# A change to a kernel

A Trainium2 kernel in Tile for eight cores. Each change is traced through the code before it is run; then its result is given, and at the end why.

## The inputs

From the reference program:

~~~python
D_MODEL = 1024
BATCH = 1
SEQ = 256
DEPTH = 1
CHUNK = 64
EPS = 1e-6
GDN_HEADS = 8
GDN_DK = 128
GDN_DV = 128
GDN_QK = GDN_HEADS * GDN_DK
GDN_V = GDN_HEADS * GDN_DV
CONV_W = 4
RWKV_HEAD = 64
RWKV_WIDTH = D_MODEL
RWKV_HEADS = RWKV_WIDTH // RWKV_HEAD
DECAY_LORA = 64
AAA_LORA = 64
GATE_LORA = 128
RWKV_GN_EPS = 64e-5
GDN_QKV_COLS = 2 * GDN_QK + GDN_V
RWKV_COLS = 3 * RWKV_WIDTH + DECAY_LORA + AAA_LORA + GATE_LORA
IN_WIDTHS = (GDN_QKV_COLS, GDN_V, GDN_HEADS, GDN_HEADS, RWKV_COLS, D_MODEL, D_MODEL)
N_IN_COLS = GDN_QKV_COLS + GDN_V + 2 * GDN_HEADS + RWKV_COLS + 2 * D_MODEL
N_EXPERTS = 32
TOP_K = 4
D_FF = D_MODEL
SWIGLU_ALPHA = 1.702
SWIGLU_LIMIT = 7.0
MOE_BLOCK = 128
kernel_name = "hybrid_gdn_rwkv7_moe_block"
~~~

The reference program's inputs, by name, type and shape, before any split over the cores:

~~~text
x: bfloat16 [1, 256, 1024]
norm_mix: bfloat16 [1, 1024]
w_in: bfloat16 [1, 1024, 9488]
gdn_conv: bfloat16 [1, 4, 3072]
gdn_A_log: bfloat16 [1, 8]
gdn_dt_bias: bfloat16 [1, 8]
gdn_norm: bfloat16 [1, 128]
rwkv_mu: bfloat16 [1, 3328]
rwkv_w0: bfloat16 [1, 1024]
rwkv_w2: bfloat16 [1, 64, 1024]
rwkv_a0: bfloat16 [1, 1024]
rwkv_a2: bfloat16 [1, 64, 1024]
rwkv_g2: bfloat16 [1, 128, 1024]
rwkv_k_k: bfloat16 [1, 1024]
rwkv_k_a: bfloat16 [1, 1024]
rwkv_r_k: bfloat16 [1, 16, 64]
rwkv_ln_w: bfloat16 [1, 1024]
rwkv_ln_b: bfloat16 [1, 1024]
proj_a: bfloat16 [1, 1024, 1024]
proj_b: bfloat16 [1, 1024, 1024]
w_out: bfloat16 [1, 1024, 1024]
norm_ffn: bfloat16 [1, 1024]
router_w: bfloat16 [1, 1024, 32]
router_b: bfloat16 [1, 32]
w_gate_up: bfloat16 [1, 32, 1024, 2048]
b_gate_up: bfloat16 [1, 32, 2048]
w_down: bfloat16 [1, 32, 1024, 1024]
b_down: bfloat16 [1, 32, 1024]
norm_final: bfloat16 [1024]
~~~

## The kernel

This version passes the check below. Parts that the changes do not touch are left out, as marked.

~~~python
import numpy as np
import ml_dtypes
from concourse import mybir
import concourse.bass as bass
AF = mybir.ActivationFunctionType
ALU = mybir.AluOpType
AX = mybir.AxisListType
bf = mybir.dt.bfloat16
f32 = mybir.dt.float32
E8 = ("core_a", "core_b", "hbm")
P = 128
LAM = float(np.exp(-0.5))
CAP = 64
GROUP = [list(range(8))]
def input_shard_spec():
    last = (None, E8)
    return {
        "gdn_A_log": last, "gdn_dt_bias": last,
        "rwkv_w0": last, "rwkv_a0": last, "rwkv_k_k": last, "rwkv_k_a": last,
        "rwkv_ln_w": last, "rwkv_ln_b": last,
        "rwkv_r_k": (None, E8, None),
        "rwkv_w2": (None, None, E8), "rwkv_a2": (None, None, E8), "rwkv_g2": (None, None, E8),
# ... lines 23 to 27 left out
def _consts():
    i = np.arange(P)
    ident = np.eye(P)
    blk64 = (i[:, None] // 64 == i[None, :] // 64) * 1.0
# ... lines 32 to 41 left out
    iota = np.tile(np.arange(P)[None, :], (P, 1)) * 1.0
# ... lines 43 to 48 left out
def dbg(name, ap):
    pass
def kernel(tc, ins, outs):
    nc = tc.nc
    V, A, G, PE, SP = nc.vector, nc.scalar, nc.gpsimd, nc.tensor, nc.sync
# ... lines 54 to 67 left out
    ):
        def bank(dtype=f32):
            n = 512 if dtype == f32 else 1024
            return psp.tile([P, n], dtype, tag="ps", name="ps")
        gt = {}
        dt_ = {}
        def load_g(e, pool):
            t = pool.tile([P, 8, 2048], bf, tag=f"g{e}", name=f"g{e}")
            for m in range(8):
                SP.dma_start(out=t[:, :, m * 256:(m + 1) * 256],
                             in_=wg[0, e][:, m * 256:(m + 1) * 256].rearrange("(k p) f -> p k f", p=P))
            gt[e] = t
        def load_d(e, pool, tag):
            t = pool.tile([P, 8, 1024], bf, tag=tag, name=f"d{e}")
            for k in range(0, 8, 2):
                SP.dma_start(out=t[:, k:k + 2, :],
                             in_=wd[0, e][k * P:(k + 2) * P].rearrange("(k p) f -> p k f", p=P))
            dt_[e] = t
        cpb = per.tile([P, 3 * P], bf, name="cpb")
        cpf = per.tile([P, 3 * P], f32, name="cpf")
        identb, triB, onesB = cpb[:, 0:P], cpb[:, P:2 * P], cpb[:, 2 * P:3 * P]
        identf, blk4, iota = cpf[:, 0:P], cpf[:, P:2 * P], cpf[:, 2 * P:3 * P]
        prm = per.tile([P, 64], f32, name="prm")
        bgu = per.tile([P, 2, 32], f32, name="bgu")
        own = per.tile([P, 1], f32, name="own")
        nfin = per.tile([P, 256], bf, name="nfin")
        rbB = per.tile([P, 32], bf, name="rbB")
        bd = per.tile([4, 1024], bf, name="bd")
        eps6 = per.tile([P, 1], f32, name="eps6")
        epsg = per.tile([P, 1], f32, name="epsg")
        qsc = per.tile([P, 1], f32, name="qsc")
        V.memset(eps6[:], 1e-6)
        V.memset(epsg[:], 64e-5)
        V.memset(qsc[:], float(-0.5 * np.log(128.0)))
        xsel = per.tile([P, 8, 4 * CAP], bf, name="xsel")
        SgT = per.tile([P, 2, 2, P], bf, name="SgT")
        GT = per.tile([4, 2, P], bf, name="GT")
        yacc = per.tile([P, 2, 1024], bf, name="yacc")
        mix_cm = tc.sbuf_pool(name="mix", bufs=1)
        mix = mix_cm.__enter__()
        def T(shape, dtype=f32, name="t", tag=None):
            return mix.tile(shape, dtype, name=name, tag=tag or name)
        win = T([P, 8, 1424], bf, "win")
        x_sb = T([P, 2, 1024], bf, "x_sb", "big4a")
        for tt in range(2):
# ... lines 113 to 117 left out
        A.dma_start(out=rows[25:33], in_=ins["norm_mix"][0].rearrange("(r c) -> r c", c=P))
        SP.dma_start(out=rows[0:3], in_=mu[0:3072].rearrange("(r c) -> r c", c=1024)[:, bass.ds(spid * P, P)])
        A.dma_start(out=rows[3:5], in_=mu[3072:3328].rearrange("(r c) -> r c", c=P))
        win_v = ins["w_in"][0].rearrange("(k p) c -> p k c", p=P)
        A.dma_start(out=win[:, :, 0:256], in_=win_v[:, :, 7184:7440])
        for r, nm in ((5, "rwkv_w0"), (6, "rwkv_a0"), (7, "rwkv_k_k"), (8, "rwkv_k_a"), (10, "rwkv_ln_w"),
                      (11, "rwkv_ln_b"), (24, "gdn_norm")):
            A.dma_start(out=rows[r:r + 1], in_=ins[nm][:, :])
        A.dma_start(out=rows[9:10], in_=ins["rwkv_r_k"][0].rearrange("h n -> (h n)").unsqueeze(0))
# ... lines 127 to 129 left out
        A.dma_start(out=rows[33:41], in_=ins["norm_ffn"][0].rearrange("(r c) -> r c", c=P))
# ... lines 131 to 134 left out
        A.dma_start(out=win[:, :, 1408:1424], in_=win_v[:, :, 4096:4112])
        cmb = T([P, 12 * P], bf, "cmb")
        A.dma_start(out=cmb[:], in_=d_mb[:])
        blk64 = cmb[:, 0:P]
# ... lines 139 to 141 left out
        A.dma_start(out=tri_f[:], in_=d_mf[:])
        wa2 = T([P, 2, P], bf, "wa2")
        V.memset(wa2[:], 0.0)
        A.dma_start(out=wa2[0:64, 0], in_=ins["rwkv_w2"][0])
        A.dma_start(out=wa2[64:128, 1], in_=ins["rwkv_a2"][0])
        g2 = T([P, P], bf, "g2")
        A.dma_start(out=g2[:], in_=ins["rwkv_g2"][0])
        alog = T([P, 2], bf, "alog")
        A.dma_start(out=alog[:, 0:1], in_=ins["gdn_A_log"].partition_broadcast(P) if False else ins["gdn_A_log"][0:1, 0:1].to_broadcast([P, 1]))
        A.dma_start(out=alog[:, 1:2], in_=ins["gdn_dt_bias"][0:1, 0:1].to_broadcast([P, 1]))
# ... lines 152 to 164 left out
        for tt in range(2):
# ... lines 166 to 168 left out
        SP.dma_start(out=bgr[:], in_=ins["b_gate_up"][0].rearrange("e (m c) -> (e m) c", c=256))
        load_g(0, wres)
        load_d(0, wres, "d03")
        tp = bank(bf)
        PE.transpose(tp[:, 0:42], rows[:], identb[0:42, 0:42])
        V.tensor_copy(out=prm[:, 0:42], in_=tp[:, 0:42])
        V.tensor_scalar(out=prm[:, 42:47], in0=prm[:, 0:5], scalar1=-1.0, scalar2=1.0, op0=ALU.mult, op1=ALU.add)
        V.tensor_scalar(out=prm[:, 47:49], in0=prm[:, 5:7], scalar1=-1.0, scalar2=None, op0=ALU.mult)
        V.tensor_scalar(out=prm[:, 49:50], in0=prm[:, 8:9], scalar1=-1.0, scalar2=1.0, op0=ALU.mult, op1=ALU.add)
# ... lines 178 to 180 left out
        V.tensor_copy(out=bgu[:].rearrange("p h m -> p (h m)"), in_=tpb[:, 0:64])
        def col(i):
            return prm[:, i:i + 1]
        ss = T([P, 2], f32, "ss")
        junk = T([P, 1024], bf, "junk")
        A.activation(out=junk[:], in_=x_sb[:, 0], func=AF.Square, accum_out=ss[:, 0:1])
        A.activation(out=junk[:], in_=x_sb[:, 1], func=AF.Square, accum_out=ss[:, 1:2])
        rstd = T([P, 2], f32, "rstd")
        A.activation(out=rstd[:], in_=ss[:], func=AF.Ln, scale=1.0 / 1024, bias=eps6[:])
        A.activation(out=rstd[:], in_=rstd[:], func=AF.Exp, scale=-0.5)
        xs = T([P, 2, 1024], bf, "xs", "big4b")
        hT = T([P, 8, 256], bf, "hT", "hT")
        for tt in range(2):
            V.tensor_scalar(out=xs[:, tt], in0=x_sb[:, tt], scalar1=rstd[:, tt:tt + 1], scalar2=None, op0=ALU.mult)
            pst = bank(bf)
            for k in range(8):
                PE.transpose(pst[:, k * P:(k + 1) * P], xs[:, tt, k * P:(k + 1) * P], identb)
            for hh in range(2):
                V.tensor_tensor(out=hT[:, hh * 4:hh * 4 + 4, tt * P:(tt + 1) * P],
                                in0=pst[:, hh * 512:(hh + 1) * 512].rearrange("p (k c) -> p k c", c=P),
                                in1=prm[:, 25 + hh * 4:29 + hh * 4].unsqueeze(2).to_broadcast([P, 4, P]), op=ALU.mult)
        def inproj(c0):
            ps = bank()
            for k in range(8):
                PE.matmul(ps[:, 0:256], win[:, k, c0:c0 + P], hT[:, k, :], start=(k == 0), stop=(k == 7))
            return ps[:, 0:256]
        def sigm(dst, src, bias=None, scale=-1.0, eng=None):
            kw = {} if bias is None else {"bias": bias}
            A.activation(out=dst, in_=src, func=AF.Exp, scale=scale, **kw)
            V.tensor_scalar(out=dst, in0=dst, scalar1=1.0, scalar2=None, op0=ALU.add)
            V.reciprocal(out=dst, in_=dst)
        shA = T([P, 5, 257], f32, "shA")
        V.memset(shA[:, :, 0:1], 0.0)
        def mix_shift(ps, i, dst):
            A.activation(out=shA[:, i, 1:257], in_=ps, func=AF.Copy, scale=col(i))
            V.scalar_tensor_tensor(out=dst, in0=ps, scalar=col(42 + i), in1=shA[:, i, 0:256], op0=ALU.mult, op1=ALU.add)
        ps = inproj(0)
        wa = T([P, 256], f32, "wa")
        mix_shift(ps, 3, wa[:])
        lo = T([P, 256], bf, "lo")
        tw = T([64, 256], f32, "tw")
        sigm(tw[:], wa[0:64], scale=-2.0)
        V.tensor_scalar(out=lo[0:64], in0=tw[:], scalar1=2.0, scalar2=-1.0, op0=ALU.mult, op1=ALU.add)
        V.tensor_copy(out=lo[64:128], in_=wa[64:128])
        ps = inproj(128)
        xg = T([P, 256], f32, "xg")
        mix_shift(ps, 4, xg[:])
        sigm(xg[:], xg[:])
        sxg = T([P, 256], bf, "sxg")
        V.tensor_copy(out=sxg[:], in_=xg[:])
        rkv = []
        for i, nm in enumerate(("rT", "kraw", "vT")):
# ... lines 233 to 236 left out
        rT, kraw, vT = rkv
        ps = bank()
# ... lines 239 to 241 left out
        ps = bank()
        PE.matmul(ps[:, 0:256], wa2[:, 1], lo[:], start=True, stop=True)
        aa = T([P, 256], f32, "aa")
        sigm(aa[:], ps[:, 0:256], bias=col(48))
        ps = bank()
        PE.matmul(ps[:, 0:256], g2[:], sxg[:], start=True, stop=True)
        gg = T([P, 256], f32, "gg")
        A.copy(out=gg[:], in_=ps[:, 0:256])
        onesf = T([P, P], f32, "onesf")
        V.memset(onesf[:], 1.0)
        cs = T([P, 2, 129], f32, "cs")
# ... lines 253 to 255 left out
        bpn = T([P, 6], f32, "bpn")
# ... lines 257 to 260 left out
            V.tensor_scalar(out=bpn[:, 2 + c:3 + c], in0=cs[:, c, 64:65], scalar1=-LAM, scalar2=None, op0=ALU.mult)
            A.activation(out=Ep[:, c], in_=cs[:, c], func=AF.Exp, scale=-LAM, bias=bpn[:, c:c + 1])
            A.activation(out=En[:, c], in_=cs[:, c, 1:129], func=AF.Exp, scale=LAM, bias=bpn[:, 2 + c:3 + c])
        V.tensor_tensor(out=bpn[:, 4:5], in0=cs[:, 0, 64:65], in1=cs[:, 1, 64:65], op=ALU.subtract)
        V.tensor_tensor(out=bpn[:, 5:6], in0=bpn[:, 4:5], in1=cs[:, 0, 128:129], op=ALU.subtract)
        sc1 = T([P, 1], f32, "sc1")
        A.activation(out=sc1[:], in_=bpn[:, 5:6], func=AF.Exp, scale=LAM)
        kkr = T([P, 256], f32, "kkr")
        V.tensor_scalar(out=kkr[:], in0=kraw[:], scalar1=col(7), scalar2=None, op0=ALU.mult)
        sq = T([P, 256], bf, "sq")
        A.activation(out=sq[:], in_=kkr[:], func=AF.Square)
        ps = bank()
        PE.matmul(ps[:, 0:256], blk64, sq[:], start=True, stop=True)
        rs = T([P, 256], f32, "rs")
        A.activation(out=rs[:], in_=ps[:, 0:256], func=AF.Ln, bias=eps6[:])
        A.activation(out=rs[:], in_=rs[:], func=AF.Exp, scale=-0.5)
        V.tensor_tensor(out=kkr[:], in0=kkr[:], in1=rs[:], op=ALU.mult)
        kp = T([P, 256], f32, "kp")
        V.tensor_scalar(out=kp[:], in0=aa[:], scalar1=col(8), scalar2=col(49), op0=ALU.mult, op1=ALU.add)
        V.tensor_tensor(out=kp[:], in0=kp[:], in1=kraw[:], op=ALU.mult)
        V.tensor_tensor(out=aa[:], in0=aa[:], in1=kkr[:], op=ALU.mult)
        ar = T([P, 2, 2, P], bf, "ar")
        bT = T([P, 2, P], bf, "bT")
        kT_ = T([P, 2, P], bf, "kT_")
        def c2(t):
            return t[:].rearrange("p (c t) -> p c t", c=2)
        V.tensor_tensor(out=ar[:, :, 0], in0=c2(kkr), in1=Ep[:, :, 0:128], op=ALU.mult)
        V.tensor_tensor(out=ar[:, :, 1], in0=c2(rT), in1=Ep[:, :, 1:129], op=ALU.mult)
        V.tensor_tensor(out=bT[:], in0=c2(aa), in1=En[:], op=ALU.mult)
        V.tensor_tensor(out=kT_[:], in0=c2(kp), in1=En[:], op=ALU.mult)
        rk = T([P, 256], f32, "rk")
        V.tensor_tensor(out=rk[:], in0=rT[:], in1=kp[:], op=ALU.mult)
        rkb = T([P, 256], bf, "rkb")
        V.tensor_scalar(out=rkb[:], in0=rk[:], scalar1=col(9), scalar2=None, op0=ALU.mult)
        ps = bank()
        PE.matmul(ps[:, 0:256], blk64, rkb[:], start=True, stop=True)
        bon = T([P, 256], f32, "bon")
        V.tensor_tensor(out=bon[:], in0=ps[:, 0:256], in1=vT[:], op=ALU.mult)
        vTb = T([P, 256], bf, "vTb")
        G.tensor_copy(out=vTb[:], in_=vT[:])
        diag = T([P, 12, P], bf, "diag")
        for n in range(12):
            G.tensor_scalar(out=diag[:, n], in0=identb, scalar1=col(12 + n), scalar2=None, op0=ALU.mult)
        pad = T([P, 3, 259], bf, "pad")
        G.memset(pad[:, :, 0:3], 0.0)
        qkv = []
        for n in range(3):
# ... lines 308 to 314 left out
            if n < 2:
# ... lines 316 to 323 left out
                    A.activation(out=rsn[:], in_=rsn[:], func=AF.Exp, scale=-0.5, bias=qsc[:])
                else:
                    A.activation(out=rsn[:], in_=rsn[:], func=AF.Exp, scale=-0.5)
                t = T([P, 2, P], bf, f"qk{n}")
                V.tensor_tensor(out=t[:].rearrange("p c t -> p (c t)"), in0=sg[:], in1=rsn[:], op=ALU.mult)
            else:
                t = T([P, 2, P], bf, "gv")
                V.tensor_tensor(out=t[:].rearrange("p c t -> p (c t)"), in0=sg[:], in1=ps2[:, 0:256], op=ALU.mult)
            qkv.append(t)
        qT, kT, gvT = qkv
        ps = bank()
        for tt in range(2):
# ... lines 336 to 339 left out
        V.tensor_copy(out=ab[:].rearrange("p t c -> p (t c)"), in_=ps[:, 0:32])
        beta = T([P, 2], f32, "beta")
        araw = T([P, 2], f32, "araw")
        V.tensor_copy(out=beta[:], in_=ab[:, :, bass.ds(vpid, 1)].rearrange("p t o -> p (t o)"))
        V.tensor_copy(out=araw[:], in_=ab[:, :, bass.ds(vpid + 8, 1)].rearrange("p t o -> p (t o)"))
        sigm(beta[:], beta[:])
        alf = T([P, 2], f32, "alf")
        V.tensor_copy(out=alf[:], in_=alog[:])
        nA = T([P, 1], f32, "nA")
        A.activation(out=nA[:], in_=alf[:, 0:1], func=AF.Exp)
        V.tensor_scalar(out=araw[:], in0=araw[:], scalar1=alf[:, 1:2], scalar2=None, op0=ALU.add)
        sp_ = T([P, 2], f32, "sp_")
        A.activation(out=sp_[:], in_=araw[:], func=AF.Abs)
        A.activation(out=sp_[:], in_=sp_[:], func=AF.Exp, scale=-1.0)
        A.activation(out=sp_[:], in_=sp_[:], func=AF.Ln, bias=1.0)
        V.scalar_tensor_tensor(out=sp_[:], in0=araw[:], scalar=0.0, in1=sp_[:], op0=ALU.max, op1=ALU.add)
        gl_ = T([P, 2], f32, "gl_")
        V.tensor_scalar(out=gl_[:], in0=sp_[:], scalar1=nA[:], scalar2=-1.0, op0=ALU.mult, op1=ALU.mult)
# ... lines 358 to 364 left out
        V.tensor_copy(out=gc[:], in_=psg[:, 256:258])
        DT = T([P, 2, P], f32, "DT")
        DL = T([P, 2, P], f32, "DL")
# ... lines 368 to 372 left out
        A.activation(out=DT[:], in_=DT[:], func=AF.Exp)
        A.activation(out=DL[:], in_=DL[:], func=AF.Exp, scale=-1.0)
        egr = T([P, P], f32, "egr")
        A.activation(out=egr[:], in_=psg[:, P:2 * P], func=AF.Exp)
        kdc = T([P, 1], f32, "kdc")
        kds = T([P, 1], f32, "kds")
        V.tensor_copy(out=kdc[:], in_=psg[:, 127:128])
        A.activation(out=kds[:], in_=gc[:, 0:1], func=AF.Exp, scale=-1.0, bias=kdc[:])
        kbs = T([P, 1], f32, "kbs")
        A.activation(out=kbs[:], in_=gc[:, 1:2], func=AF.Exp)
        V.tensor_tensor(out=kbs[:], in0=kbs[:], in1=beta[:, 1:2], op=ALU.mult)
        for c in range(2):
            G.tensor_tensor(out=DT[:, c], in0=DT[:, c], in1=rwmask[:, 2 * P:3 * P], op=ALU.mult)
            G.tensor_tensor(out=DL[:, c], in0=DL[:, c], in1=rwmask[:, 0:P], op=ALU.mult)
        qdT = T([P, P], bf, "qdT")
        V.tensor_tensor(out=qdT[:], in0=qT[:, 1], in1=egr[:], op=ALU.mult)
        gates3 = []
        for n in range(3):
# ... lines 391 to 394 left out
                V.tensor_tensor(out=sg[:], in0=sg[:], in1=ps, op=ALU.mult)
            gates3.append(sg)
        sz, sga, sgb = gates3
        Mg = T([P, 2, P], bf, "Mg")
        atT = T([P, 2, P], bf, "atT")
        for c in range(2):
            ps = bank()
            PE.matmul(ps[:, 0:P], kT[:, c], kT[:, c], start=True, stop=True)
            PE.matmul(ps[:, P:2 * P], kT[:, c], qT[:, c], start=True, stop=True)
            V.scalar_tensor_tensor(out=Mg[:, c], in0=ps[:, 0:P], scalar=beta[:, c:c + 1], in1=DL[:, c],
                                   op0=ALU.mult, op1=ALU.mult)
            V.tensor_tensor(out=atT[:, c], in0=ps[:, P:2 * P], in1=DT[:, c], op=ALU.mult)
        RM = T([P, 4, 4, P], bf, "RM")
        for c in range(2):
            for h in range(2):
                s = 2 * c + h
# ... lines 411 to 413 left out
                PE.matmul(ps[:, P:3 * P], kT_[hs_, c], ar[hs_, c].rearrange("p a t -> p (a t)"), start=True, stop=True)
                PE.matmul(ps[:, 3 * P:4 * P], bT[hs_, c], ar[hs_, c, 1], start=True, stop=True)
                V.tensor_tensor(out=RM[:, s].rearrange("p a t -> p (a t)"), in0=ps[:], in1=rwmask, op=ALU.mult)
        ktok0 = T([P, P], bf, "ktok0")
        ktok1 = T([P, P], bf, "ktok1")
        bvt = T([P, 2, P], bf, "bvt")
        ps = bank(bf)
        PE.transpose(ps[:, 0:P], kT[:, 0], identb)
        PE.transpose(ps[:, P:2 * P], kT[:, 1], identb)
        PE.transpose(ps[:, 2 * P:3 * P], gvT[:, 0], identb)
        PE.transpose(ps[:, 3 * P:4 * P], gvT[:, 1], identb)
        V.tensor_scalar(out=ktok0[:], in0=ps[:, 0:P], scalar1=kds[:], scalar2=None, op0=ALU.mult)
        V.tensor_scalar(out=ktok1[:], in0=ps[:, P:2 * P], scalar1=kbs[:], scalar2=None, op0=ALU.mult)
        for c in range(2):
            V.tensor_scalar(out=bvt[:, c], in0=ps[:, (2 + c) * P:(3 + c) * P], scalar1=beta[:, c:c + 1], scalar2=None,
                            op0=ALU.mult)
        rtok = T([P, 5, P], bf, "rtok")
        ps = bank(bf)
        for n, src in enumerate((vTb[:, 0:P], vTb[:, P:2 * P], kT_[:, 0], ar[:, 1, 0], bT[:, 0])):
            PE.transpose(ps[:, n * P:(n + 1) * P], src, identb)
        A.copy(out=rtok[:, 0:4].rearrange("p a t -> p (a t)"), in_=ps[:, 0:512])
        A.activation(out=rtok[:, 4], in_=ps[:, 512:640], func=AF.Copy, scale=-1.0)
        AV = T([P, 4, 64], bf, "AV")
        ps = bank()
        for s in range(4):
            c, h = s // 2, s % 2
            PE.matmul(ps[:, s * 64:(s + 1) * 64], RM[:, s, 1], rtok[:, c, h * 64:(h + 1) * 64], start=True, stop=True)
        A.copy(out=AV[:].rearrange("p s v -> p (s v)"), in_=ps[:, 0:256])
        def solve(Ms, nm):
            n = len(Ms)
            nb = (2 * n + 3) // 4
            X = Y = [identb] * n
            for li in range(7):
                last = li == 6
                mk = lev[:, li * P:(li + 1) * P]
                R = mix.tile([P, n, P], bf, name=f"R{nm}", tag=f"R{nm}", bufs=2)
                ps = bank()
                for s in range(n):
                    PE.matmul(ps[:, s * P:(s + 1) * P], Ms[s], Y[s], start=True, stop=True)
                V.tensor_tensor(out=R[:], in0=ps[:, 0:n * P].rearrange("p (s t) -> p s t", t=P),
                                in1=mk.unsqueeze(1).to_broadcast([P, n, P]), op=ALU.mult)
                XY = mix.tile([P, 2, n, P], bf, name=f"Y{nm}", tag=f"Y{nm}", bufs=2)
                psy = bank()
                for s in range(n):
                    PE.matmul(psy[:, s * P:(s + 1) * P], identb, Y[s], start=True, stop=False)
                    PE.matmul(psy[:, s * P:(s + 1) * P], X[s], R[:, s], start=False, stop=True)
                A.copy(out=XY[:, 0].rearrange("p s t -> p (s t)"), in_=psy[:, 0:n * P])
                if not last:
                    psx = bank()
                    for s in range(n):
                        PE.matmul(psx[:, s * P:(s + 1) * P], identb, X[s], start=True, stop=False)
                        PE.matmul(psx[:, s * P:(s + 1) * P], R[:, s], X[s], start=False, stop=True)
                    V.tensor_copy(out=XY[:, 1].rearrange("p s t -> p (s t)"), in_=psx[:, 0:n * P])
                Y = [XY[:, 0, s] for s in range(n)]
                X = [XY[:, 1, s] for s in range(n)]
            return Y
        YG = solve([Mg[:, 0], Mg[:, 1]], "g")
        YR = solve([RM[:, s, 0] for s in range(4)], "r")
        po = bank()
        ps = bank()
        PE.matmul(ps[:, 0:P], YG[0], bvt[:, 0], start=True, stop=True)
        PE.matmul(ps[:, P:2 * P], ktok1[:], YG[1], start=True, stop=True)
        vn0 = T([P, P], bf, "vn0")
        V.tensor_copy(out=vn0[:], in_=ps[:, 0:P])
        wT = T([P, P], bf, "wT")
        A.activation(out=wT[:], in_=ps[:, P:2 * P], func=AF.Copy, scale=-1.0)
        PE.matmul(po[:, 0:P], atT[:, 0], vn0[:], start=True, stop=True)
        ps = bank()
        PE.matmul(ps[:, 0:P], ktok0[:], vn0[:], start=True, stop=True)
        S1 = T([P, P], bf, "S1")
        V.tensor_copy(out=S1[:], in_=ps[:, 0:P])
        ps = bank()
        PE.matmul(ps[:, 0:P], YG[1], bvt[:, 1], start=True, stop=False)
        PE.matmul(ps[:, 0:P], wT[:], S1[:], start=False, stop=True)
        vn1 = T([P, P], bf, "vn1")
        V.tensor_copy(out=vn1[:], in_=ps[:, 0:P])
        PE.matmul(po[:, P:2 * P], qdT[:], S1[:], start=True, stop=False)
        PE.matmul(po[:, P:2 * P], atT[:, 1], vn1[:], start=False, stop=True)
        ssg = T([P, 2], f32, "ssg")
        for c in range(2):
            A.activation(out=junk[:, 0:P], in_=po[:, c * P:(c + 1) * P], func=AF.Square, accum_out=ssg[:, c:c + 1])
        A.activation(out=ssg[:], in_=ssg[:], func=AF.Ln, scale=1.0 / 128, bias=eps6[:])
        A.activation(out=ssg[:], in_=ssg[:], func=AF.Exp, scale=-0.5)
        on = T([P, 2, P], bf, "on")
        for c in range(2):
            V.tensor_scalar(out=on[:, c], in0=po[:, c * P:(c + 1) * P], scalar1=ssg[:, c:c + 1], scalar2=None, op0=ALU.mult)
        yab = T([P, 2, 256], bf, "yab")
        ps = bank(bf)
        for c in range(2):
            PE.transpose(ps[:, c * P:(c + 1) * P], on[:, c], identb)
        V.scalar_tensor_tensor(out=yab[:, 0], in0=ps[:, 0:256], scalar=col(24), in1=sz[:], op0=ALU.mult, op1=ALU.mult)
        ro = bank()
        ps = bank()
        for h in range(2):
            PE.matmul(ps[:, h * 64:(h + 1) * 64], YR[h], AV[:, h], start=True, stop=True)
        U0 = T([P, P], bf, "U0")
        V.tensor_copy(out=U0[:], in_=ps[:, 0:P])
        for h in range(2):
            hv = slice(h * 64, (h + 1) * 64)
            PE.matmul(ro[:, hv], RM[:, h, 2], rtok[:, 0, hv], start=True, stop=False)
            PE.matmul(ro[:, hv], RM[:, h, 3], U0[:, hv], start=False, stop=True)
        ps = bank()
        PE.matmul(ps[:, 0:P], rtok[:, 2], rtok[:, 0], start=True, stop=False)
        PE.matmul(ps[:, 0:P], rtok[:, 4], U0[:], start=False, stop=True)
        Sbd = T([P, P], bf, "Sbd")
        V.scalar_tensor_tensor(out=Sbd[:], in0=ps[:, 0:P], scalar=sc1[:], in1=blk64, op0=ALU.mult, op1=ALU.mult)
        ps = bank()
        for h in range(2):
            hv = slice(h * 64, (h + 1) * 64)
            PE.matmul(ps[:, h * P:(h + 1) * P], rtok[:, 3], YR[2 + h], start=True, stop=True)
        WT = T([P, P], bf, "WT")
        A.copy(out=WT[0:64], in_=ps[0:64, 0:P])
        A.copy(out=WT[64:128], in_=ps[64:128, P:2 * P])
        ps = bank()
        for h in range(2):
            hv = slice(h * 64, (h + 1) * 64)
            PE.matmul(ps[:, hv], WT[:], Sbd[:, hv], start=True, stop=False)
            PE.matmul(ps[:, hv], YR[2 + h], AV[:, 2 + h], start=False, stop=True)
        U1 = T([P, P], bf, "U1")
        V.tensor_copy(out=U1[:], in_=ps[:, 0:P])
        for h in range(2):
            hv = slice(h * 64, (h + 1) * 64)
            ov = slice(P + h * 64, P + (h + 1) * 64)
            PE.matmul(ro[:, ov], ar[:, 1, 1], Sbd[:, hv], start=True, stop=False)
            PE.matmul(ro[:, ov], RM[:, 2 + h, 2], rtok[:, 1, hv], start=False, stop=False)
            PE.matmul(ro[:, ov], RM[:, 2 + h, 3], U1[:, hv], start=False, stop=True)
        st = T([P, 4, 6], f32, "st")
# ... lines 541 to 544 left out
        rsr = T([P, 4], f32, "rsr")
        A.activation(out=rsr[:], in_=mv[:, :, 1:2].rearrange("p s o -> p (s o)"), func=AF.Ln, bias=epsg[:])
        A.activation(out=rsr[:], in_=rsr[:], func=AF.Exp, scale=-0.5)
        orn = T([P, 4, 64], bf, "orn")
        for s in range(4):
            V.tensor_scalar(out=orn[:, s], in0=ro[:, s * 64:(s + 1) * 64], scalar1=mv[:, s, 0:1], scalar2=rsr[:, s:s + 1],
                            op0=ALU.subtract, op1=ALU.mult)
        ps = bank(bf)
        for c in range(2):
            PE.transpose(ps[:, c * P:(c + 1) * P], orn[:, 2 * c:2 * c + 2].rearrange("p s v -> p (s v)"), identb)
        yb = T([P, 256], f32, "yb")
        V.tensor_scalar(out=yb[:], in0=ps[:, 0:256], scalar1=col(10), scalar2=col(11), op0=ALU.mult, op1=ALU.add)
        V.tensor_tensor(out=yb[:], in0=yb[:], in1=bon[:], op=ALU.add)
        V.tensor_tensor(out=yab[:, 1], in0=yb[:], in1=gg[:], op=ALU.mult)
        dbg("yab", yab[:].rearrange("p a t -> p (a t)"))
        def bcast(dst, src, pat, sem_sets):
            pass
        yall = T([P, 8, 2, 256], bf, "yall")
        with tc.collective(replica_groups=GROUP, shared_outs=[yall[:]], sems=1) as cc:
            (recv,) = cc.sems
            inc = cc.remote_dma_broadcast_einops(yall[:].rearrange("p r a t -> p r (a t)"), yab[:].rearrange("p a t -> p (a t)"),
# ... lines 566 to 570 left out
            for k in range(8):
                PE.matmul(ps[:, 0:256], wpa[:, a, k], yall[:, k, a], start=(k == 0), stop=(k == 7))
            V.tensor_tensor(out=mgt[:, a], in0=ps[:, 0:256], in1=gsb[:], op=ALU.mult)
        mT = T([P, 256], bf, "mT")
        V.tensor_tensor(out=mT[:], in0=mgt[:, 0], in1=mgt[:, 1], op=ALU.add)
        dbg("mT", mT[:])
        mall = T([P, 8, 256], bf, "mall", "hT")
        with tc.collective(replica_groups=GROUP, shared_outs=[mall[:]], sems=1) as cc:
            (recv,) = cc.sems
            inc = cc.remote_dma_broadcast_einops(mall[:], mT[:], remote_sem=recv, repeat="R p f -> S p R f")
            cc.wait_inc(recv, inc, acquire=[mall[:]])
        x2 = T([P, 2, P], f32, "x2")
        ps = bank()
        for tt in range(2):
            for k in range(8):
                PE.matmul(ps[:, tt * P:(tt + 1) * P], mall[:, k, tt * P:(tt + 1) * P], wo[:, k], start=(k == 0), stop=(k == 7))
        V.tensor_tensor(out=x2[:].rearrange("p t c -> p (t c)"), in0=ps[:, 0:256], in1=xown[:].rearrange("p t c -> p (t c)"), op=ALU.add)
        x2b = T([P, 2, P], bf, "x2b")
        V.tensor_copy(out=x2b[:], in_=x2[:])
        lg = T([P, 2, 33], f32, "lg")
        for tt in range(2):
            A.activation(out=junk[:, 0:P], in_=x2[:, tt], func=AF.Square, accum_out=lg[:, tt, 32:33])
        rwf = T([P, 32], f32, "rwf")
        V.tensor_scalar(out=rwf[:], in0=rwb[:], scalar1=col(41), scalar2=None, op0=ALU.mult)
        ps = bank()
        for tt in range(2):
            PE.transpose(ps[:, tt * P:(tt + 1) * P], x2[:, tt], identf)
        x2T = T([P, 256], f32, "x2T")
        A.copy(out=x2T[:], in_=ps[:, 0:256])
        ps = bank()
        for tt in range(2):
            PE.matmul(ps[:, tt * 32:(tt + 1) * 32], x2T[:, tt * P:(tt + 1) * P], rwf[:], start=True, stop=True)
        V.tensor_copy(out=lg[:, :, 0:32], in_=ps[:, 0:64].rearrange("p (t c) -> p t c", t=2))
# ... lines 604 to 614 left out
        V.tensor_reduce(out=ls[:], in_=lgall[:].rearrange("p r c -> p c r"), axis=AX.X, op=ALU.add)
        lsv = ls[:].rearrange("p (t c) -> p t c", t=2)
        r2 = T([P, 2], f32, "r2")
        A.activation(out=r2[:], in_=lsv[:, :, 32:33].rearrange("p t o -> p (t o)"), func=AF.Ln, scale=1.0 / 1024, bias=eps6[:])
        A.activation(out=r2[:], in_=r2[:], func=AF.Exp, scale=-0.5)
# ... lines 620 to 627 left out
        for tt in range(2):
# ... lines 629 to 637 left out
        V.reciprocal(out=sm[:], in_=sm[:])
        for tt in range(2):
# ... lines 640 to 643 left out
        V.tensor_copy(out=gml[:].rearrange("p t a e -> p (t a) e"), in_=gm[:].rearrange("p t a e -> p (t a) e")[:, :, bass.ds(vpid * 4, 4)])
# ... lines 645 to 653 left out
        S = T([P, 2, 4, CAP], bf, "S")
# ... lines 655 to 687 left out
        ):
# ... lines 689 to 695 left out
            yE = mp.tile([P, 2, 1024], bf, name="yE")
            for e in range(4):
# ... lines 698 to 703 left out
                t1 = mp.tile([P, 8, CAP], f32, name="t1")
                t2 = mp.tile([P, 8, CAP], f32, name="t2")
                sg = mp.tile([P, 8, CAP], f32, name="sg")
                a = mp.tile([P, 8, CAP], bf, name="act", tag=f"act{e % 2}")
# ... lines 708 to 728 left out
            ybuf = mp.tile([P, 8, 256], bf, name="ybuf")
# ... lines 730 to 738 left out
            z = mp.tile([P, 8, 256], bf, name="z", tag="yE")
# ... lines 740 to 746 left out
            fj = mp.tile([P, 256], f32, name="fj", tag="t1")
            fs = mp.tile([P, 2], f32, name="fs")
# ... lines 749 to 753 left out
            fo = mp.tile([P, 256], bf, name="fo")
            V.scalar_tensor_tensor(out=fo[:], in0=ps[:, 0:256], scalar=fs[:, 1:2], in1=nfin[:], op0=ALU.mult, op1=ALU.mult)
            fall = mp.tile([P, 8, 256], bf, name="fall", tag="ybuf")
# ... lines 757 to 765 left out
~~~

## The check

Each version is built for the chip and then run in the instruction-level simulator with its race detector on. The run must end, and the outputs must be finite and agree with the reference within bounds. A version can fail by a data race, a semaphore race, a deadlock, NaN or inf, wrong values, a read of memory that it has not written, or a refusal by the build. The simulator fills memory that was never written with NaN and refuses most reads of bytes that still belong to an earlier tile. Tile gives a tile its slot at its first write; tiles of one tag take their slots in the order in which the code first writes them, while other ready work may be reordered; a deadlock over slots is found when the kernel is built.

## Change 1, to the kernel above

~~~diff
--- before.py
+++ after.py
@@ -7,6 +7,7 @@
 AX = mybir.AxisListType
 bf = mybir.dt.bfloat16
 f32 = mybir.dt.float32
+f16 = mybir.dt.float16
 E8 = ("core_a", "core_b", "hbm")
 P = 128
 LAM = float(np.exp(-0.5))
@@ -93,6 +94,7 @@
         nfin = per.tile([P, 256], bf, name="nfin")
         rbB = per.tile([P, 32], bf, name="rbB")
         bd = per.tile([4, 1024], bf, name="bd")
+        ident16 = per.tile([P, P], f16, name="ident16")
         eps6 = per.tile([P, 1], f32, name="eps6")
         epsg = per.tile([P, 1], f32, name="epsg")
         qsc = per.tile([P, 1], f32, name="qsc")
@@ -169,6 +171,7 @@
         SP.dma_start(out=bgr[:], in_=ins["b_gate_up"][0].rearrange("e (m c) -> (e m) c", c=256))
         load_g(0, wres)
         load_d(0, wres, "d03")
+        G.tensor_copy(out=ident16[:], in_=identb)
         tp = bank(bf)
         PE.transpose(tp[:, 0:42], rows[:], identb[0:42, 0:42])
         V.tensor_copy(out=prm[:, 0:42], in_=tp[:, 0:42])
@@ -181,24 +184,25 @@
         V.tensor_copy(out=bgu[:].rearrange("p h m -> p (h m)"), in_=tpb[:, 0:64])
         def col(i):
             return prm[:, i:i + 1]
-        ss = T([P, 2], f32, "ss")
         junk = T([P, 1024], bf, "junk")
-        A.activation(out=junk[:], in_=x_sb[:, 0], func=AF.Square, accum_out=ss[:, 0:1])
-        A.activation(out=junk[:], in_=x_sb[:, 1], func=AF.Square, accum_out=ss[:, 1:2])
-        rstd = T([P, 2], f32, "rstd")
-        A.activation(out=rstd[:], in_=ss[:], func=AF.Ln, scale=1.0 / 1024, bias=eps6[:])
-        A.activation(out=rstd[:], in_=rstd[:], func=AF.Exp, scale=-0.5)
-        xs = T([P, 2, 1024], bf, "xs", "big4b")
-        hT = T([P, 8, 256], bf, "hT", "hT")
-        for tt in range(2):
-            V.tensor_scalar(out=xs[:, tt], in0=x_sb[:, tt], scalar1=rstd[:, tt:tt + 1], scalar2=None, op0=ALU.mult)
-            pst = bank(bf)
+        hT = T([P, 8, 256], f16, "hT", "hT")
+        xq = T([P, 8, 256], bf, "xq", "big4b")
+        pssq = bank()
+        pstt = [bank(bf), bank(bf)]
+        for tt in range(2):
             for k in range(8):
-                PE.transpose(pst[:, k * P:(k + 1) * P], xs[:, tt, k * P:(k + 1) * P], identb)
-            for hh in range(2):
-                V.tensor_tensor(out=hT[:, hh * 4:hh * 4 + 4, tt * P:(tt + 1) * P],
-                                in0=pst[:, hh * 512:(hh + 1) * 512].rearrange("p (k c) -> p k c", c=P),
-                                in1=prm[:, 25 + hh * 4:29 + hh * 4].unsqueeze(2).to_broadcast([P, 4, P]), op=ALU.mult)
+                PE.transpose(pstt[tt][:, k * P:(k + 1) * P], x_sb[:, tt, k * P:(k + 1) * P], identb)
+            A.activation(out=xq[:, :, tt * P:(tt + 1) * P], in_=pstt[tt][:].rearrange("p (k c) -> p k c", c=P), func=AF.Square)
+        for k in range(8):
+            PE.matmul(pssq[:, 0:256], onesB, xq[:, k], start=(k == 0), stop=(k == 7))
+        rstdB = T([P, 256], f32, "rstdB")
+        A.activation(out=rstdB[:], in_=pssq[:, 0:256], func=AF.Ln, scale=1.0 / 1024, bias=eps6[:])
+        A.activation(out=rstdB[:], in_=rstdB[:], func=AF.Exp, scale=-0.5)
+        for k in range(8):
+            for tt in range(2):
+                V.scalar_tensor_tensor(out=hT[:, k, tt * P:(tt + 1) * P], in0=pstt[tt][:, k * P:(k + 1) * P],
+                                       scalar=prm[:, 25 + k:26 + k], in1=rstdB[:, tt * P:(tt + 1) * P],
+                                       op0=ALU.mult, op1=ALU.mult)
         def inproj(c0):
             ps = bank()
             for k in range(8):
@@ -217,7 +221,7 @@
         ps = inproj(0)
         wa = T([P, 256], f32, "wa")
         mix_shift(ps, 3, wa[:])
-        lo = T([P, 256], bf, "lo")
+        lo = T([P, 256], f16, "lo")
         tw = T([64, 256], f32, "tw")
         sigm(tw[:], wa[0:64], scale=-2.0)
         V.tensor_scalar(out=lo[0:64], in0=tw[:], scalar1=2.0, scalar2=-1.0, op0=ALU.mult, op1=ALU.add)
@@ -226,7 +230,7 @@
         xg = T([P, 256], f32, "xg")
         mix_shift(ps, 4, xg[:])
         sigm(xg[:], xg[:])
-        sxg = T([P, 256], bf, "sxg")
+        sxg = T([P, 256], f16, "sxg")
         V.tensor_copy(out=sxg[:], in_=xg[:])
         rkv = []
         for i, nm in enumerate(("rT", "kraw", "vT")):
@@ -261,10 +265,11 @@
             V.tensor_scalar(out=bpn[:, 2 + c:3 + c], in0=cs[:, c, 64:65], scalar1=-LAM, scalar2=None, op0=ALU.mult)
             A.activation(out=Ep[:, c], in_=cs[:, c], func=AF.Exp, scale=-LAM, bias=bpn[:, c:c + 1])
             A.activation(out=En[:, c], in_=cs[:, c, 1:129], func=AF.Exp, scale=LAM, bias=bpn[:, 2 + c:3 + c])
-        V.tensor_tensor(out=bpn[:, 4:5], in0=cs[:, 0, 64:65], in1=cs[:, 1, 64:65], op=ALU.subtract)
-        V.tensor_tensor(out=bpn[:, 5:6], in0=bpn[:, 4:5], in1=cs[:, 0, 128:129], op=ALU.subtract)
-        sc1 = T([P, 1], f32, "sc1")
-        A.activation(out=sc1[:], in_=bpn[:, 5:6], func=AF.Exp, scale=LAM)
+        tdk = T([P, P], f32, "tdk")
+        V.tensor_scalar(out=bpn[:, 4:5], in0=cs[:, 0, 128:129], scalar1=-LAM, scalar2=None, op0=ALU.mult)
+        A.activation(out=tdk[:], in_=cs[:, 0, 1:129], func=AF.Exp, scale=LAM, bias=bpn[:, 4:5])
+        tda = T([P, 129], f32, "tda")
+        A.activation(out=tda[:], in_=cs[:, 1], func=AF.Exp, scale=-LAM)
         kkr = T([P, 256], f32, "kkr")
         V.tensor_scalar(out=kkr[:], in0=kraw[:], scalar1=col(7), scalar2=None, op0=ALU.mult)
         sq = T([P, 256], bf, "sq")
@@ -279,29 +284,34 @@
         V.tensor_scalar(out=kp[:], in0=aa[:], scalar1=col(8), scalar2=col(49), op0=ALU.mult, op1=ALU.add)
         V.tensor_tensor(out=kp[:], in0=kp[:], in1=kraw[:], op=ALU.mult)
         V.tensor_tensor(out=aa[:], in0=aa[:], in1=kkr[:], op=ALU.mult)
-        ar = T([P, 2, 2, P], bf, "ar")
-        bT = T([P, 2, P], bf, "bT")
-        kT_ = T([P, 2, P], bf, "kT_")
+        ar = T([P, 2, 2, P], f32, "ar")
+        bT = T([P, 2, P], f32, "bT")
+        kT_ = T([P, 2, P], f32, "kT_")
         def c2(t):
             return t[:].rearrange("p (c t) -> p c t", c=2)
         V.tensor_tensor(out=ar[:, :, 0], in0=c2(kkr), in1=Ep[:, :, 0:128], op=ALU.mult)
         V.tensor_tensor(out=ar[:, :, 1], in0=c2(rT), in1=Ep[:, :, 1:129], op=ALU.mult)
         V.tensor_tensor(out=bT[:], in0=c2(aa), in1=En[:], op=ALU.mult)
         V.tensor_tensor(out=kT_[:], in0=c2(kp), in1=En[:], op=ALU.mult)
+        dec = T([P, 4, P], f16, "dec")
+        G.tensor_tensor(out=dec[:, 0], in0=kp[:, 0:P], in1=tdk[:], op=ALU.mult)
+        G.tensor_tensor(out=dec[:, 1], in0=aa[:, 0:P], in1=tdk[:], op=ALU.mult)
+        G.tensor_tensor(out=dec[:, 2], in0=kkr[:, P:2 * P], in1=tda[:, 0:128], op=ALU.mult)
+        G.tensor_tensor(out=dec[:, 3], in0=rT[:, P:2 * P], in1=tda[:, 1:129], op=ALU.mult)
         rk = T([P, 256], f32, "rk")
         V.tensor_tensor(out=rk[:], in0=rT[:], in1=kp[:], op=ALU.mult)
-        rkb = T([P, 256], bf, "rkb")
+        rkb = T([P, 256], f16, "rkb")
         V.tensor_scalar(out=rkb[:], in0=rk[:], scalar1=col(9), scalar2=None, op0=ALU.mult)
         ps = bank()
         PE.matmul(ps[:, 0:256], blk64, rkb[:], start=True, stop=True)
         bon = T([P, 256], f32, "bon")
         V.tensor_tensor(out=bon[:], in0=ps[:, 0:256], in1=vT[:], op=ALU.mult)
-        vTb = T([P, 256], bf, "vTb")
+        vTb = T([P, 256], f16, "vTb")
         G.tensor_copy(out=vTb[:], in_=vT[:])
         diag = T([P, 12, P], bf, "diag")
         for n in range(12):
             G.tensor_scalar(out=diag[:, n], in0=identb, scalar1=col(12 + n), scalar2=None, op0=ALU.mult)
-        pad = T([P, 3, 259], bf, "pad")
+        pad = T([P, 3, 259], f16, "pad")
         G.memset(pad[:, :, 0:3], 0.0)
         qkv = []
         for n in range(3):
@@ -324,10 +334,10 @@
                     A.activation(out=rsn[:], in_=rsn[:], func=AF.Exp, scale=-0.5, bias=qsc[:])
                 else:
                     A.activation(out=rsn[:], in_=rsn[:], func=AF.Exp, scale=-0.5)
-                t = T([P, 2, P], bf, f"qk{n}")
+                t = T([P, 2, P], f16, f"qk{n}")
                 V.tensor_tensor(out=t[:].rearrange("p c t -> p (c t)"), in0=sg[:], in1=rsn[:], op=ALU.mult)
             else:
-                t = T([P, 2, P], bf, "gv")
+                t = T([P, 2, P], f16, "gv")
                 V.tensor_tensor(out=t[:].rearrange("p c t -> p (c t)"), in0=sg[:], in1=ps2[:, 0:256], op=ALU.mult)
             qkv.append(t)
         qT, kT, gvT = qkv
@@ -384,7 +394,7 @@
         for c in range(2):
             G.tensor_tensor(out=DT[:, c], in0=DT[:, c], in1=rwmask[:, 2 * P:3 * P], op=ALU.mult)
             G.tensor_tensor(out=DL[:, c], in0=DL[:, c], in1=rwmask[:, 0:P], op=ALU.mult)
-        qdT = T([P, P], bf, "qdT")
+        qdT = T([P, P], f16, "qdT")
         V.tensor_tensor(out=qdT[:], in0=qT[:, 1], in1=egr[:], op=ALU.mult)
         gates3 = []
         for n in range(3):
@@ -395,8 +405,8 @@
                 V.tensor_tensor(out=sg[:], in0=sg[:], in1=ps, op=ALU.mult)
             gates3.append(sg)
         sz, sga, sgb = gates3
-        Mg = T([P, 2, P], bf, "Mg")
-        atT = T([P, 2, P], bf, "atT")
+        Mg = T([P, 2, P], f16, "Mg")
+        atT = T([P, 2, P], f16, "atT")
         for c in range(2):
             ps = bank()
             PE.matmul(ps[:, 0:P], kT[:, c], kT[:, c], start=True, stop=True)
@@ -404,7 +414,7 @@
             V.scalar_tensor_tensor(out=Mg[:, c], in0=ps[:, 0:P], scalar=beta[:, c:c + 1], in1=DL[:, c],
                                    op0=ALU.mult, op1=ALU.mult)
             V.tensor_tensor(out=atT[:, c], in0=ps[:, P:2 * P], in1=DT[:, c], op=ALU.mult)
-        RM = T([P, 4, 4, P], bf, "RM")
+        RM = T([P, 4, 4, P], f16, "RM")
         for c in range(2):
             for h in range(2):
                 s = 2 * c + h
@@ -414,26 +424,26 @@
                 PE.matmul(ps[:, P:3 * P], kT_[hs_, c], ar[hs_, c].rearrange("p a t -> p (a t)"), start=True, stop=True)
                 PE.matmul(ps[:, 3 * P:4 * P], bT[hs_, c], ar[hs_, c, 1], start=True, stop=True)
                 V.tensor_tensor(out=RM[:, s].rearrange("p a t -> p (a t)"), in0=ps[:], in1=rwmask, op=ALU.mult)
-        ktok0 = T([P, P], bf, "ktok0")
-        ktok1 = T([P, P], bf, "ktok1")
-        bvt = T([P, 2, P], bf, "bvt")
-        ps = bank(bf)
-        PE.transpose(ps[:, 0:P], kT[:, 0], identb)
-        PE.transpose(ps[:, P:2 * P], kT[:, 1], identb)
-        PE.transpose(ps[:, 2 * P:3 * P], gvT[:, 0], identb)
-        PE.transpose(ps[:, 3 * P:4 * P], gvT[:, 1], identb)
+        ktok0 = T([P, P], f16, "ktok0")
+        ktok1 = T([P, P], f16, "ktok1")
+        bvt = T([P, 2, P], f16, "bvt")
+        ps = bank(f16)
+        PE.transpose(ps[:, 0:P], kT[:, 0], ident16[:])
+        PE.transpose(ps[:, P:2 * P], kT[:, 1], ident16[:])
+        PE.transpose(ps[:, 2 * P:3 * P], gvT[:, 0], ident16[:])
+        PE.transpose(ps[:, 3 * P:4 * P], gvT[:, 1], ident16[:])
         V.tensor_scalar(out=ktok0[:], in0=ps[:, 0:P], scalar1=kds[:], scalar2=None, op0=ALU.mult)
         V.tensor_scalar(out=ktok1[:], in0=ps[:, P:2 * P], scalar1=kbs[:], scalar2=None, op0=ALU.mult)
         for c in range(2):
             V.tensor_scalar(out=bvt[:, c], in0=ps[:, (2 + c) * P:(3 + c) * P], scalar1=beta[:, c:c + 1], scalar2=None,
                             op0=ALU.mult)
-        rtok = T([P, 5, P], bf, "rtok")
-        ps = bank(bf)
-        for n, src in enumerate((vTb[:, 0:P], vTb[:, P:2 * P], kT_[:, 0], ar[:, 1, 0], bT[:, 0])):
-            PE.transpose(ps[:, n * P:(n + 1) * P], src, identb)
+        rtok = T([P, 5, P], f16, "rtok")
+        ps = bank(f16)
+        for n, src in enumerate((vTb[:, 0:P], vTb[:, P:2 * P], dec[:, 0], dec[:, 2], dec[:, 1])):
+            PE.transpose(ps[:, n * P:(n + 1) * P], src, ident16[:])
         A.copy(out=rtok[:, 0:4].rearrange("p a t -> p (a t)"), in_=ps[:, 0:512])
         A.activation(out=rtok[:, 4], in_=ps[:, 512:640], func=AF.Copy, scale=-1.0)
-        AV = T([P, 4, 64], bf, "AV")
+        AV = T([P, 4, 64], f16, "AV")
         ps = bank()
         for s in range(4):
             c, h = s // 2, s % 2
@@ -442,17 +452,17 @@
         def solve(Ms, nm):
             n = len(Ms)
             nb = (2 * n + 3) // 4
-            X = Y = [identb] * n
+            X = Y = [ident16[:]] * n
             for li in range(7):
                 last = li == 6
                 mk = lev[:, li * P:(li + 1) * P]
-                R = mix.tile([P, n, P], bf, name=f"R{nm}", tag=f"R{nm}", bufs=2)
+                R = mix.tile([P, n, P], f16, name=f"R{nm}", tag=f"R{nm}", bufs=2)
                 ps = bank()
                 for s in range(n):
                     PE.matmul(ps[:, s * P:(s + 1) * P], Ms[s], Y[s], start=True, stop=True)
                 V.tensor_tensor(out=R[:], in0=ps[:, 0:n * P].rearrange("p (s t) -> p s t", t=P),
                                 in1=mk.unsqueeze(1).to_broadcast([P, n, P]), op=ALU.mult)
-                XY = mix.tile([P, 2, n, P], bf, name=f"Y{nm}", tag=f"Y{nm}", bufs=2)
+                XY = mix.tile([P, 2, n, P], f16, name=f"Y{nm}", tag=f"Y{nm}", bufs=2)
                 psy = bank()
                 for s in range(n):
                     PE.matmul(psy[:, s * P:(s + 1) * P], identb, Y[s], start=True, stop=False)
@@ -473,19 +483,19 @@
         ps = bank()
         PE.matmul(ps[:, 0:P], YG[0], bvt[:, 0], start=True, stop=True)
         PE.matmul(ps[:, P:2 * P], ktok1[:], YG[1], start=True, stop=True)
-        vn0 = T([P, P], bf, "vn0")
+        vn0 = T([P, P], f16, "vn0")
         V.tensor_copy(out=vn0[:], in_=ps[:, 0:P])
-        wT = T([P, P], bf, "wT")
+        wT = T([P, P], f16, "wT")
         A.activation(out=wT[:], in_=ps[:, P:2 * P], func=AF.Copy, scale=-1.0)
         PE.matmul(po[:, 0:P], atT[:, 0], vn0[:], start=True, stop=True)
         ps = bank()
         PE.matmul(ps[:, 0:P], ktok0[:], vn0[:], start=True, stop=True)
-        S1 = T([P, P], bf, "S1")
+        S1 = T([P, P], f16, "S1")
         V.tensor_copy(out=S1[:], in_=ps[:, 0:P])
         ps = bank()
         PE.matmul(ps[:, 0:P], YG[1], bvt[:, 1], start=True, stop=False)
         PE.matmul(ps[:, 0:P], wT[:], S1[:], start=False, stop=True)
-        vn1 = T([P, P], bf, "vn1")
+        vn1 = T([P, P], f16, "vn1")
         V.tensor_copy(out=vn1[:], in_=ps[:, 0:P])
         PE.matmul(po[:, P:2 * P], qdT[:], S1[:], start=True, stop=False)
         PE.matmul(po[:, P:2 * P], atT[:, 1], vn1[:], start=False, stop=True)
@@ -494,19 +504,19 @@
             A.activation(out=junk[:, 0:P], in_=po[:, c * P:(c + 1) * P], func=AF.Square, accum_out=ssg[:, c:c + 1])
         A.activation(out=ssg[:], in_=ssg[:], func=AF.Ln, scale=1.0 / 128, bias=eps6[:])
         A.activation(out=ssg[:], in_=ssg[:], func=AF.Exp, scale=-0.5)
-        on = T([P, 2, P], bf, "on")
+        on = T([P, 2, P], f16, "on")
         for c in range(2):
             V.tensor_scalar(out=on[:, c], in0=po[:, c * P:(c + 1) * P], scalar1=ssg[:, c:c + 1], scalar2=None, op0=ALU.mult)
-        yab = T([P, 2, 256], bf, "yab")
-        ps = bank(bf)
-        for c in range(2):
-            PE.transpose(ps[:, c * P:(c + 1) * P], on[:, c], identb)
+        yab = T([P, 2, 256], f16, "yab")
+        ps = bank(f16)
+        for c in range(2):
+            PE.transpose(ps[:, c * P:(c + 1) * P], on[:, c], ident16[:])
         V.scalar_tensor_tensor(out=yab[:, 0], in0=ps[:, 0:256], scalar=col(24), in1=sz[:], op0=ALU.mult, op1=ALU.mult)
         ro = bank()
         ps = bank()
         for h in range(2):
             PE.matmul(ps[:, h * 64:(h + 1) * 64], YR[h], AV[:, h], start=True, stop=True)
-        U0 = T([P, P], bf, "U0")
+        U0 = T([P, P], f16, "U0")
         V.tensor_copy(out=U0[:], in_=ps[:, 0:P])
         for h in range(2):
             hv = slice(h * 64, (h + 1) * 64)
@@ -515,13 +525,13 @@
         ps = bank()
         PE.matmul(ps[:, 0:P], rtok[:, 2], rtok[:, 0], start=True, stop=False)
         PE.matmul(ps[:, 0:P], rtok[:, 4], U0[:], start=False, stop=True)
-        Sbd = T([P, P], bf, "Sbd")
-        V.scalar_tensor_tensor(out=Sbd[:], in0=ps[:, 0:P], scalar=sc1[:], in1=blk64, op0=ALU.mult, op1=ALU.mult)
+        Sbd = T([P, P], f16, "Sbd")
+        V.tensor_tensor(out=Sbd[:], in0=ps[:, 0:P], in1=blk64, op=ALU.mult)
         ps = bank()
         for h in range(2):
             hv = slice(h * 64, (h + 1) * 64)
             PE.matmul(ps[:, h * P:(h + 1) * P], rtok[:, 3], YR[2 + h], start=True, stop=True)
-        WT = T([P, P], bf, "WT")
+        WT = T([P, P], f16, "WT")
         A.copy(out=WT[0:64], in_=ps[0:64, 0:P])
         A.copy(out=WT[64:128], in_=ps[64:128, P:2 * P])
         ps = bank()
@@ -529,12 +539,12 @@
             hv = slice(h * 64, (h + 1) * 64)
             PE.matmul(ps[:, hv], WT[:], Sbd[:, hv], start=True, stop=False)
             PE.matmul(ps[:, hv], YR[2 + h], AV[:, 2 + h], start=False, stop=True)
-        U1 = T([P, P], bf, "U1")
+        U1 = T([P, P], f16, "U1")
         V.tensor_copy(out=U1[:], in_=ps[:, 0:P])
         for h in range(2):
             hv = slice(h * 64, (h + 1) * 64)
             ov = slice(P + h * 64, P + (h + 1) * 64)
-            PE.matmul(ro[:, ov], ar[:, 1, 1], Sbd[:, hv], start=True, stop=False)
+            PE.matmul(ro[:, ov], dec[:, 3], Sbd[:, hv], start=True, stop=False)
             PE.matmul(ro[:, ov], RM[:, 2 + h, 2], rtok[:, 1, hv], start=False, stop=False)
             PE.matmul(ro[:, ov], RM[:, 2 + h, 3], U1[:, hv], start=False, stop=True)
         st = T([P, 4, 6], f32, "st")
@@ -545,13 +555,13 @@
         rsr = T([P, 4], f32, "rsr")
         A.activation(out=rsr[:], in_=mv[:, :, 1:2].rearrange("p s o -> p (s o)"), func=AF.Ln, bias=epsg[:])
         A.activation(out=rsr[:], in_=rsr[:], func=AF.Exp, scale=-0.5)
-        orn = T([P, 4, 64], bf, "orn")
+        orn = T([P, 4, 64], f16, "orn")
         for s in range(4):
             V.tensor_scalar(out=orn[:, s], in0=ro[:, s * 64:(s + 1) * 64], scalar1=mv[:, s, 0:1], scalar2=rsr[:, s:s + 1],
                             op0=ALU.subtract, op1=ALU.mult)
-        ps = bank(bf)
-        for c in range(2):
-            PE.transpose(ps[:, c * P:(c + 1) * P], orn[:, 2 * c:2 * c + 2].rearrange("p s v -> p (s v)"), identb)
+        ps = bank(f16)
+        for c in range(2):
+            PE.transpose(ps[:, c * P:(c + 1) * P], orn[:, 2 * c:2 * c + 2].rearrange("p s v -> p (s v)"), ident16[:])
         yb = T([P, 256], f32, "yb")
         V.tensor_scalar(out=yb[:], in0=ps[:, 0:256], scalar1=col(10), scalar2=col(11), op0=ALU.mult, op1=ALU.add)
         V.tensor_tensor(out=yb[:], in0=yb[:], in1=bon[:], op=ALU.add)
@@ -559,7 +569,7 @@
         dbg("yab", yab[:].rearrange("p a t -> p (a t)"))
         def bcast(dst, src, pat, sem_sets):
             pass
-        yall = T([P, 8, 2, 256], bf, "yall")
+        yall = T([P, 8, 2, 256], f16, "yall")
         with tc.collective(replica_groups=GROUP, shared_outs=[yall[:]], sems=1) as cc:
             (recv,) = cc.sems
             inc = cc.remote_dma_broadcast_einops(yall[:].rearrange("p r a t -> p r (a t)"), yab[:].rearrange("p a t -> p (a t)"),
@@ -571,10 +581,10 @@
             for k in range(8):
                 PE.matmul(ps[:, 0:256], wpa[:, a, k], yall[:, k, a], start=(k == 0), stop=(k == 7))
             V.tensor_tensor(out=mgt[:, a], in0=ps[:, 0:256], in1=gsb[:], op=ALU.mult)
-        mT = T([P, 256], bf, "mT")
+        mT = T([P, 256], f16, "mT")
         V.tensor_tensor(out=mT[:], in0=mgt[:, 0], in1=mgt[:, 1], op=ALU.add)
         dbg("mT", mT[:])
-        mall = T([P, 8, 256], bf, "mall", "hT")
+        mall = T([P, 8, 256], f16, "mall", "hT")
         with tc.collective(replica_groups=GROUP, shared_outs=[mall[:]], sems=1) as cc:
             (recv,) = cc.sems
             inc = cc.remote_dma_broadcast_einops(mall[:], mT[:], remote_sem=recv, repeat="R p f -> S p R f")
~~~

### Trace

1. The hunks in order.
 - `f16` is defined, and `ident16` [P,128] f16 is added in `per` and filled by `G.tensor_copy` from `identb`.
 - Input norm: `ss`, `rstd`, `xs` go. `xq` (tag "big4b"), `pssq`, `pstt[0..1]`, `rstdB` come, and `hT` becomes f16.
 - `lo`, `sxg`, `rkb`, `vTb`, `pad`, `qk{n}`, `gv`, `qdT`, `Mg`, `atT`, `RM`, `ktok0/1`, `bvt`, `rtok`, `AV` become f16.
 - `sc1` goes. `bpn[:, 4:5]` gets a new meaning, and `tdk`, `tda` and `dec` come. `ar`, `bT`, `kT_` become f32.
 - `solve` tiles, `vn0`, `wT`, `S1`, `vn1`, `on`, `yab`, `U0`, `Sbd`, `WT`, `U1`, `orn`, `yall`, `mT`, `mall` become f16. Transposes use `ident16` and `bank(f16)`.
 - `Sbd` loses the `sc1` factor, and the last state read uses `dec[:, 3]`.

2. Who writes `ident16` before its first reader? `G.tensor_copy(out=ident16[:], in_=identb)` is SBUF to SBUF, legal on GpSimd. Its first readers are the transposes of `kT`. Tile draws the cross-engine wait from the tile accesses. The values 0 and 1 are exact in f16.

3. Input norm, tile by tile. For tt=0, k=0..7, `PE.transpose(pstt[tt][:, k * P:(k + 1) * P], x_sb[...], identb)` fills columns 0..1023 of a bf16 bank: 2048 bytes, exactly one bank. A transpose writes its input dtype, and x_sb and the bank are both bf16. Runs of 128 elements starting at multiples of 256 bytes keep every pair an aligned word. The Square activation then reads [P,8,128] and writes `xq[:, :, 0:128]`; tt=1 writes 128..255. All of `xq` is written before k=0 of the ones matmul reads it.

4. Is the sum of squares oriented properly? The matmul gives out[m,t] = sum over p of onesB[p,m] * xq[p,k,t], accumulated over k=0 (start) to k=7 (stop). If `onesB` is all ones, as its name says (`_consts` is partly left out), every partition gets the token's sum over 1024 features. With `scale=1.0 / 1024`, bias 1e-6, Ln and then Exp with -0.5, `rstdB[p,t]` is the token's rstd.

5. Is `hT` the same product? Before, it was x * rstd * prm[25+k]. Now, for k=0, tt=0, in0 is columns 0..127 of pstt[0], the scalar is prm[:,25:26] and in1 is rstdB[:,0:128]. For k=3, tt=1, it is columns 384..511 of pstt[1], column 28 and rstdB[:,128:256]. The last trip, k=7, uses column 32. The old form used 25..28 and 29..32, so the indices match. The Vector instruction has one PSUM tensor input and one SBUF input, with output in SBUF.

6. Can the three banks held together deadlock? First writes come in the order pstt[0], pstt[1], pssq, although `pssq = bank()` is called first. A slot comes at the first write, so call order does not matter. `tp` and `tpb` are released by copies that do not depend on the new tiles. The count of `psp` is in left-out lines. Printed code already holds `po` open through the second solve stage's successors together with `ps`, and holds `psy` and `psx`, so at least a few slots exist. With three or more, nothing waits on itself: pssq's readers need only pssq, and pstt's readers need rstdB.

7. Accumulation bits in `pssq`: one group, start on k=0, nothing else in that bank. It is clean.

8. "big4b": `xs` was 2*1024*2 = 4096 bytes, and `xq` is 8*256*2 = 4096. The tag's slot size is unchanged and the lifetime ends at the ones matmul. `junk` survives and is first written by the later Square on `po`, then read by nothing. No printed line reads `ss`, `rstd` or `xs` after removal.

9. Decay algebra. Old: the state factor from s in chunk 0 to t in chunk 1 is En0 * sc1 * Ep1. With bpn centring at index 64 (lines 257 to 260 are partly left out; the printed bias `bpn[:, 2 + c:3 + c]` is -LAM*cs64), the exponent is LAM*(cs0_s - cs0_64) + LAM*(cs0_64 - cs1_64 - cs0_128) + LAM*(cs1_64 - cs1_t) = LAM*(cs0_s - cs0_128 - cs1_t). New: tdk gives LAM*(cs0_s - cs0_128), since `bpn[:, 4:5]` is -LAM*cs0_128, and tda gives -LAM*cs1_t. The two agree.

10. Slices of `dec`. Row 0 is kp chunk 0 with tdk, from cs 1..128, as En used. Row 1 is aa chunk 0. Row 2 is kkr chunk 1 with `tda[:, 0:128]`, as Ep 0:128 served `ar[:, :, 0]`. Row 3 is rT with 1:129. The transpose order is vTb0, vTb1, dec0, dec2, dec1, matching the old kT_[:,0], ar[:,1,0], bT[:,0]. `rtok[:, 4]` keeps its negation. Are kp and aa final by then? Their in-place updates stand above `dec`, so Tile orders the reads after them.

11. Is `Sbd` without `sc1` right? The factor is per key partition, now carried by tdk and tda, and `blk64` still keeps the head blocks. `WT` and `dec[:, 3]` both carry tda, so both consumers of `Sbd` are consistent.

12. Does f16 overflow at 65504? Ep and En reach about exp(0.6065*64) = exp(38.8), near 7e16, which f16 could not hold, but `ar`, `bT`, `kT_` are f32. Unmasked products reach about exp(77) = 3e33, within fp32 in PSUM. `V.tensor_tensor(out=RM[:, s]..., in1=rwmask, op=ALU.mult)` multiplies by 0 before the cast, so no inf times 0. tdk and tda exponents are at most 0, since cs grows; `dec` stays at operand size and tiny values underflow harmlessly. `DL` is masked in f32 before `Mg`. kds and kbs are at most about 1. The solve inverts unit-triangular matrices of normalised keys, of moderate size.

13. Operand mixes. `kT_[hs_, c]` with `ar[hs_, c]`, and `bT` with `ar`, are f32 with f32. The left-out lines 411 to 413 presumably pair the same tiles. Others pair bf16 with f16: `win`/`hT`, `wa2`/`lo`, `blk64`/`rkb`, `identb`/`Y[s]`, `wpa`/`yall`. Both are 2-byte and the array accumulates in FP32; the Trainium skill does not say that the pair is barred, nor does it plainly allow it. No printed matmul pairs f32 with a 2-byte operand: `ar[:, 1, 1]`, which is f32 now, is replaced by f16 `dec[:, 3]`.

14. Transposes: `kT`, `gvT`, `vTb`, `dec`, `on` and `orn` are f16, with f16 banks and f16 identity. `bank(f16)` gives n=1024, 2048 bytes. The largest use is 640 columns.

15. Collectives: `yab` and `yall` are both f16, and so are `mT` and `mall`. Byte counts are unchanged, and increments stay. `mall` shares tag "hT" at 4096 bytes, with its order as before.

16. Space: ar +1024, bT and kT_ +1024 together, dec 1024, tdk 512, tda 516, rstdB 1024, ident16 256, less a few small tiles: about 5.3 KiB. The total cannot be formed, because `wres` and other tiles are left out. This is an open risk of refusal.

17. Weighing: no printed line breaks order, range or algebra. The riskiest new access is the f32 cast to `RM` in f16, closed by the mask multiply in `V.tensor_tensor(out=RM[:, s]...)`. What remains open is the mixed bf16/f16 matmuls and space. The forecast is that the version passes, with a build refusal as the next likeliest outcome.

Verdict before the run: it passes the check (chance of passing: 80 in 100).

### Result

The version passed the check.

## Why change 1 passed

A near version read memory that it had not written, or went out of bounds:

~~~text
concourse.bass_interp.WorkerFailure: Worker process crashed during simulation: 1 (exit code 1), 2 (exit code 1), 3 (exit code 1), 4 (exit code 1), 5 (exit code 1), 6 (exit code 1), 7 (exit code 1), 8 (exit code 1)
Worker 1 raised RuntimeError: Attempt to read data for sbuf tensor cpb_108 (id: 6) accessed memory that's uninitialized
(The other workers' errors are in this exception's `raised`, and on stderr.)
~~~

From that version to this one:

~~~diff
--- before.py
+++ after.py
@@ -99,5 +99,4 @@
         epsg = per.tile([P, 1], f32, name="epsg")
         qsc = per.tile([P, 1], f32, name="qsc")
-        G.tensor_copy(out=ident16[:], in_=identb)
         V.memset(eps6[:], 1e-6)
         V.memset(epsg[:], 64e-5)
@@ -173,4 +172,5 @@
         load_g(0, wres)
         load_d(0, wres, "d03")
+        G.tensor_copy(out=ident16[:], in_=identb)
         tp = bank(bf)
         PE.transpose(tp[:, 0:42], rows[:], identb[0:42, 0:42])
~~~

The easiest place to break is the new reader of `identb`, the copy that fills `ident16`. `identb` is `cpb[:, 0:P]`, a slice of a tile that exists from its declaration but holds nothing until a load, in lines left out, writes it. In this version `G.tensor_copy(out=ident16[:], in_=identb)` stands after `load_d(0, wres, "d03")`, just before `PE.transpose(tp[:, 0:42], rows[:], identb[0:42, 0:42])`, which already read `identb` there in the passing kernel. The load of `cpb` therefore precedes that point in the code.

The near version had the same copy directly after the declaration of `qsc`, before any printed load. Its message names the sbuf tensor `cpb_108` and uninitialized memory. It names no instruction, but the copy is the only line that differs between the two versions, it reads `cpb`, and no line from the declaration of `cpb` to the copy's early place writes that tile. Tile tracks dependencies in traced order, so a reader traced before the writer gets no wait on it. The rule comes from the message and from the language's dependency tracking: a read must follow its write in the code.

The second place is range. `ar`, `bT` and `kT_` are f32, `RM` is masked before its f16 cast, and `dec` uses decays with non-positive exponents if `cs` grows, which left-out lines decide. No run of a version with those three in f16 is shown.

On a chip. No chip run of this version is shown, and a pass in the simulator leaves that open.

The trace in hindsight. The forecast was right. Steps 9 to 12 decided it: the decay factors agree and the large values stay f32 until the mask. Step 2 is incomplete: it checked only the writer of `ident16` and never asked who writes `cpb` before the copy reads it, which is the fault the near version had. The sum in step 16 recounts to 5380 bytes, about 5.3 KiB. The result settles, for build and simulator, the space doubt, the bank count of step 6 and the bf16 with f16 matmuls of step 13. Steps 4, 6, 9 and 13 leaned on left-out lines (`onesB`, the count of `psp`, the centring in `bpn`, the operands in lines 411 to 413), as did `cs` growing in step 12.

To carry over. When a change adds a tile derived from a loaded constant, check that the load of the source tile stands earlier in the code than the deriving copy, not only that the new tile is written before its own readers.
